# A change to a kernel

A Trainium2 kernel in raw Bass. Each change is traced through the code before it is run; then its result is given, and at the end why.

## The inputs

From the reference program:

~~~python
D_MODEL = 1024
BATCH = 1
SEQ = 1024
DEPTH = 1
DEC_BATCH = 8
DEC_SEQ = 4
PAST_LEN = 8192
PAGE_SIZE = 128
H_A = 4
DV_A = D_MODEL // H_A
DK_A = DV_A // 2
QK_A = H_A * DK_A
CONV_W = 4
H_B = 4
DV_B = D_MODEL // H_B
DK_B = DV_B // 2
QK_B = H_B * DK_B
GLA_RANK = 16
GLA_TAU = 16.0
CHUNK = 64
D_FF = ((8 * D_MODEL // 3 + 255) // 256) * 256
EPS = 1e-6
SPLIT_SIZES = (2 * QK_A, H_A * DV_A, H_A * DV_A, H_A, H_A,
               QK_B, QK_B, H_B * DV_B, H_B * DV_B, GLA_RANK,
               D_MODEL, D_MODEL)
N_IN = 2 * QK_A + 2 * H_A * DV_A + 2 * H_A + 2 * QK_B + 2 * H_B * DV_B + GLA_RANK + 2 * D_MODEL
kernel_name = "hybrid_mlstm_gla_adaln_step"
_drawn_inputs = setup_inputs
def setup_inputs(seed: int = 0) -> dict:
    key = jax.random.key(seed)
    ks = jax.random.split(key, 32)
    nrm = jax.random.normal
    D = D_MODEL
    inp = {}
    inp["x_prompt"] = nrm(ks[0], (BATCH, SEQ, D), jnp.float32)
    inp["x_sample"] = nrm(ks[1], (DEC_BATCH, DEC_SEQ, D), jnp.float32)
    inp["state_conv"] = nrm(ks[2], (DEPTH, DEC_BATCH, CONV_W - 1, 2 * QK_A), jnp.float32)
    inp["state_C"] = 0.1 * nrm(ks[3], (DEPTH, DEC_BATCH, H_A, DK_A, DV_A), jnp.float32)
    inp["state_n"] = nrm(ks[4], (DEPTH, DEC_BATCH, H_A, DK_A), jnp.float32)
    inp["state_m"] = 0.5 * nrm(ks[5], (DEPTH, DEC_BATCH, H_A), jnp.float32)
    inp["state_S"] = (DK_B ** -0.5) * nrm(ks[6], (DEPTH, DEC_BATCH, H_B, DK_B, DV_B), jnp.float32)
    inp["c_prompt"] = nrm(ks[7], (BATCH, D), jnp.float32)
    inp["c_sample"] = nrm(ks[8], (DEC_BATCH, D), jnp.float32)
    inp["g_norm1"] = 1.0 + 0.05 * nrm(ks[9], (DEPTH, D), jnp.float32)
    inp["g_norm2"] = 1.0 + 0.05 * nrm(ks[10], (DEPTH, D), jnp.float32)
    inp["w_ada"] = 0.5 * D ** -0.5 * nrm(ks[11], (DEPTH, D, 6 * D), jnp.float32)
    inp["b_ada"] = 0.02 * nrm(ks[12], (DEPTH, 6 * D), jnp.float32)
    inp["w_in"] = D ** -0.5 * nrm(ks[13], (DEPTH, D, N_IN), jnp.float32)
    inp["conv_w"] = 0.5 * nrm(ks[14], (DEPTH, CONV_W, 2 * QK_A), jnp.float32)
    inp["conv_b"] = 0.02 * nrm(ks[15], (DEPTH, 2 * QK_A), jnp.float32)
    inp["b_igate"] = 0.1 * nrm(ks[16], (DEPTH, H_A), jnp.float32)
    inp["b_fgate"] = jnp.linspace(3.0, 6.0, H_A, dtype=jnp.float32)[None, :] + 0.1 * nrm(ks[17], (DEPTH, H_A), jnp.float32)
    inp["g_head_a"] = 1.0 + 0.05 * nrm(ks[18], (DEPTH, H_A, DV_A), jnp.float32)
    inp["w_alpha"] = GLA_RANK ** -0.5 * nrm(ks[19], (DEPTH, GLA_RANK, QK_B), jnp.float32)
    inp["b_alpha"] = 2.0 + 0.1 * nrm(ks[20], (DEPTH, QK_B), jnp.float32)
    inp["g_head_b"] = 1.0 + 0.05 * nrm(ks[21], (DEPTH, H_B, DV_B), jnp.float32)
    inp["w_out"] = D ** -0.5 * nrm(ks[22], (DEPTH, D, D), jnp.float32)
    inp["w_ffn_gate"] = D ** -0.5 * nrm(ks[23], (DEPTH, D, D_FF), jnp.float32)
    inp["w_ffn_up"] = D ** -0.5 * nrm(ks[24], (DEPTH, D, D_FF), jnp.float32)
    inp["w_ffn_down"] = D_FF ** -0.5 * nrm(ks[25], (DEPTH, D_FF, D), jnp.float32)
    inp["g_final"] = 1.0 + 0.05 * nrm(ks[26], (D,), jnp.float32)
    return inp
def setup_inputs(seed=0):
    import zlib
    import numpy as np
    out = dict(_drawn_inputs(seed))
    spreads = {}
    factors = {'g_head_a': 7.318, 'g_head_b': 5.242, 'g_norm2': 3.851}
    for name, (base, spread) in spreads.items():
        noise = np.random.default_rng([zlib.crc32(name.encode()), seed]).standard_normal(out[name].shape)
        drawn = base * np.exp(spread * noise) if base else spread * noise
        out[name] = __import__('jax').numpy.asarray(drawn.astype(out[name].dtype))
    for name, factor in factors.items():
        out[name] = (out[name] * factor).astype(out[name].dtype)
    return out
~~~

## The kernel

This version passes the check below. Parts that the changes do not touch are left out, as marked.

~~~python
from contextlib import ExitStack
import concourse.bass as bass
from concourse import mybir
F32 = mybir.dt.float32
F32R = mybir.dt.float32r
BF16 = mybir.dt.bfloat16
U8 = mybir.dt.uint8
ALU = mybir.AluOpType
ACT = mybir.ActivationFunctionType
P = 128
D = 1024
KC = D // P
SEQ = 1024
NSEQ, SLEN = 8, 4
NS = NSEQ * SLEN
T = SEQ + NS
NC = SEQ // P
NT = NC + 1
# ... lines 19 to 24 left out
EPS = 1e-6
# ... lines 26 to 28 left out
NPC = 3
PC = T // NPC
NCOND = 1 + NSEQ
# ... lines 32 to 63 left out
class Steps:
    def __init__(self, engine, sem, per=0):
        self.e, self.sem, self.per, self.base, self.n, self.i = engine, sem, per, None, 0, 0
# ... lines 67 to 73 left out
    def did(self, ins):
        ins.then_inc(self.sem, 1)
        self.n += 1
        return self.n
    def link(self, ins):
        self.did(ins)
        self.e.wait_ge(self.sem, self.value())
def bc(ap, n):
    return ap.to_broadcast(list(ap.shape[:-1]) + [n])
def mid(ap, n):
    return ap.unsqueeze(1).to_broadcast([ap.shape[0], n, ap.shape[1]])
def setup_phase(nc, g, a):
    with ExitStack() as ctx:
        sb = lambda n, s, d=F32: ctx.enter_context(nc.sbuf_tensor(n, s, d))
        sem = lambda n: ctx.enter_context(nc.semaphore(n))
        xs = sb("x_rows", [P, NT, D])
        vr = sb("vec_rows", [P, P])
# ... lines 91 to 120 stand in the diff
            @block.sync
            def _(sp):
                def small(dst, src):
                    sp.dma_start(dst, src).then_inc(s_small, 16)
# ... lines 125 to 131 left out
                small(vr[V_AL:NV, :], a["b_alpha"].rearrange("o (r c) -> (o r) c", c=P))
                small(cr[0:1, :], a["c_prompt"])
                small(cr[1:NCOND, :], a["c_sample"])
# ... lines 135 to 147 stand in the diff
                ge = ALU.is_ge
                def keep(v, base, pattern, chan, fill=0.0, op=ge):
                    st.link(pool.affine_select(out=v, in_=v, compare_op=op, fill=fill, base=base,
# ... lines 151 to 174 left out
                st.link(pool.tensor_copy(lmf[:, NL - 1, :], g.ident[:, :]))
                st.link(pool.tensor_copy(g.lmask[:, :, :], lmf[:, :, :]))
# ... lines 177 to 184 stand in the diff
                                       ALU.subtract).then_inc(s_lo, 1)
# ... lines 186 to 192 stand in the diff
                                 g.ident[0:NCOND, 0:NCOND])
                pe.transpose(SMALLB[:, O_N:O_N + NSEQ * H], nr[:, :], g.ident[0:NSEQ * H, 0:NSEQ * H])
                m = NSEQ * (W4 - 1)
                last = None
                for k in range(KC):
                    if O_S + (k + 1) * m > 512:
                        raise ValueError("the small transposes outgrow their bank")
# ... lines 200 to 215 stand in the diff
                        n = P if t < NC else NS
                        last = pe.transpose(bank(u)[:, (t - 4 * q) * P:(t - 4 * q) * P + n], xs[0:n, t, k * P:(k + 1) * P],
                                            g.ident[0:n, 0:n])
# ... lines 219 to 237 stand in the diff
                dve.memset(ssq[:, :], 1.0).then_inc(s_t, 1)
                dve.wait_ge(s_tr, 1)
                dve.tensor_copy(cT[:, :, :], SMALLB[:, O_C:O_N].rearrange("p (k c) -> p k c", c=NCOND)).then_inc(s_trc, 1)
                st.link(dve.tensor_copy(g.vec[:, 0:NV], SMALLB[:, O_V:O_V + NV]))
                dve.tensor_copy(g.n0T[:, :], SMALLB[:, O_N:O_S])
# ... lines 243 to 264 stand in the diff
                    else:
                        v = tmp[:, u % NTMP, 0:NS].rearrange("p (b r) -> p b r", r=SLEN)
# ... lines 267 to 272 stand in the diff
         "L": ["o0", "g0", "o1", "g1"]}
NS_TILES, NW_TILES = len(TILES["S"]), len(TILES["A"])
COLUMN = {("A", "q"): (C_QB, DK), ("A", "k"): (C_KB, DK), ("A", "v"): (C_VB, DV), ("A", "o"): (C_OA, DV), ("A", "g"): (C_GA, DV),
          ("B", "q"): (C_QA, DK), ("B", "k"): (C_KA, DK), ("B", "v"): (C_VA, DV), ("B", "o"): (C_RB, DV), ("B", "g"): (C_GB, DV)}
# ... lines 277 to 283 stand in the diff
    "B": [("sums", 0)] + [(f"level{l}", 4 + 3 * l) for l in range(NL)] + [("keys", 27), ("masked", 28)]
    + [("conv_q", 6), ("taps_q", 8), ("silu_q", 10), ("vt0", 14), ("conv_k", 18), ("taps_k", 20), ("silu_k", 22), ("vt1", 26), ("gate_r0", 30), ("gate_r1", 42)]
# ... lines 286 to 341 left out
def mixer_phase(nc, g, a, loops=True):
    with ExitStack() as ctx:
        sb = lambda n, s, d=F32: ctx.enter_context(nc.sbuf_tensor(n, s, d))
        sem = lambda n: ctx.enter_context(nc.semaphore(n))
        RAW, SPL = 4, 2
        raw = sb("w_raw", [P, RAW, 4, P])
        Wh = sb("w_hi", [P, SPL, 4, P], F32R)
        Wl = sb("w_lo", [P, SPL, 4, P], F32R)
        Q = [sb("q_a", [P, T]), sb("q_b", [P, T])]
        K = [sb("k_a", [P, T]), sb("k_b", [P, T])]
        V = [sb("v_a", [P, NT, VX]), sb("v_b", [P, NT, VX])]
# ... lines 353 to 355 left out
        G = sb("gate", [P, 2, T])
        TG = sb("gate_t", [P, T])
        AT = sb("scores_t", [P, T])
        QD = sb("q_decayed", [P, T])
        KD = sb("k_decayed", [P, NT * P])
        TA = sb("temp_a", [P, T])
        TB = sb("temp_b", [P, T])
        ST = sb("sample_state", [P, NSEQ, VX])
        SS = sb("state", [P, 2, VX])
        M = sb("mix", [P, 2, T])
        HS = sb("sample_heads", [P, VX])
        QM = sb("q_masked", [P, NSEQ, NS])
        rows = sb("gate_rows", [P, T])
        cols = sb("gate_cols", [P, NT, 3 * H])
# ... lines 370 to 378 left out
        ssq = sb("head_ssq", [P, NT])
# ... lines 380 to 385 left out
        s_hi, s_lo, s_used = sem("w_hi_made"), sem("w_lo_made"), sem("w_used")
# ... lines 387 to 390 left out
        s_small, s_init = sem("small_in"), sem("buffers_set")
        s_dve, s_pool = sem("dve_chain"), sem("pool_chain")
        s_r1, s_r2, s_r3, s_rows = sem("rows_x"), sem("rows_exp"), sem("rows_args"), sem("rows_ready")
# ... lines 394 to 399 left out
        s_ms, s_sq, s_hn = sem("head_ms_ready"), sem("head_sqrt"), sem("heads_normed")
        s_gr, s_gate, s_sum = sem("gate_r"), sem("gate_ready"), sem("mixers_summed")
        s_mst = sem("mix_stored")
        s_x, s_nab, s_ln, s_b = sem("alpha_x"), sem("alpha_nab"), sem("alpha_ln"), sem("b_sums")
# ... lines 404 to 419 left out
        def piece(w, i, l, c):
            per = 3 * 2 * NW_TILES
            if w == "S":
                k, j = 3 * l + c, 0
            else:
                k, j = 3 * (NS_TILES + l + (NW_TILES if isB(w) else 0)) + c, i
            return static(j, per, k, 4)
# ... lines 427 to 447 left out
        RB = lambda n: g.ps[4 + n % NRB]
        free = lambda n: s_free[n % NRB]
        PARTS = [(0, 512), (512, 512), (SEQ, NS)]
# ... lines 451 to 470 left out
        with nc.Block() as block:
# ... lines 472 to 685 left out
            def _(act):
# ... lines 687 to 738 left out
                def window(w, i):
# ... lines 740 to 742 left out
                    for x in TIMELINE[w]:
# ... lines 744 to 753 left out
                        if name == "rows":
                            act.wait_ge(s_r1, 1)
# ... lines 756 to 766 stand in the diff
                            act.activation(Z[:, 0:ZO], CV[:, 0:ZO], ACT.Tanh, scale=0.5).then_inc(s_th, 1)
                        elif name in ("vt0", "vt1"):
                            j = int(name[2])
                            dst = V[0 if w in "SB" else 1]
# ... lines 771 to 805 left out
                        elif name in CHAIN or name == "sample_out":
# ... lines 807 to 809 left out
                            dst = v[:, c, 0:vw] if c < NC else HS[0:NS, 0:vw]
# ... lines 811 to 879 left out
            def _(dve):
# ... lines 881 to 1117 left out
                def rows_stage():
                    I, X, LF, B_, MM = M[0:H, 0, :], M[0:H, 1, :], AT[0:H, :], QD[0:H, :], TA[0:H, :]
# ... lines 1120 to 1152 left out
def ffn_phase(nc, g, a, loops=True):
    with ExitStack() as ctx:
        sb = lambda n, s, d=F32: ctx.enter_context(nc.sbuf_tensor(n, s, d))
        sem = lambda n: ctx.enter_context(nc.semaphore(n))
        RING = 4
        raw = sb("f_raw", [P, RING, 4, P])
        Wh = sb("f_hi", [P, RING, 4, P], F32R)
        Wl = sb("f_lo", [P, RING, 4, P], F32R)
        X = sb("x_t", [P, KC, T])
        NXR = 4
        XR = sb("x_tile", [P, NXR, D])
        SQ = sb("squares", [P, T])
        SQT = sb("square", [P, T])
        TH = sb("ffn_tanh", [P, T])
        SG = sb("ffn_silu", [P, T])
# ... lines 1168 to 1174 stand in the diff
        co = AC[0:KEEP, 0:D]
        stn = sb("n_rows_out", [H * NCOND, P])
        fss = sb("final_small", [P, NT, 4])
        OT, GF = XR, SQT
# ... lines 1179 to 1181 left out
        s_hi, s_lo, s_used = sem("f_hi_made"), sem("f_lo_made"), sem("f_used")
        s_piece = sem("f_pieces_full")
        s_pf = [sem(f"f_bank_free{n}") for n in range(4)]
        s_ml, s_xl = [sem(f"mix_loaded{m}") for m in range(KC)], [sem(f"x_row_loaded{m}") for m in range(NXR)]
# ... lines 1186 to 1196 stand in the diff
        w_out = a["w_out"][0].rearrange("(k p) n -> p k n", p=P)
        w_gate = a["w_ffn_gate"][0].rearrange("(k p) n -> p k n", p=P)
# ... lines 1199 to 1204 left out
        class Place:
# ... lines 1206 to 1212 left out
            def half(self, k):
                per, base = self.halves
                s, turns = static(self.j, per, base + k, RING)
                return s, turns, self.j * per + (base + k)
            def piece(self, k):
                per, base = self.pieces
                return static(self.j, per, base + k, 4)
# ... lines 1220 to 1222 left out
        def out_place(n):
            return Place(0, ["out"] * n, None)
# ... lines 1225 to 1241 left out
        def source(kind, b, k):
            if kind == "out":
                return w_out[:, 4 * k:4 * k + 4, bass.ds(b * P, P)]
            if kind == "proj":
                t, h = k // 2, k % 2
                src = w_gate if t % 2 == 0 else w_up
                return src[:, 4 * h:4 * h + 4, bass.ds(b * (2 * P) + (t // 2) * P, P)]
            n0, f = k // 2, k % 2
            rows = w_down[bass.ds(b * (2 * P) + f * P, P), 512 * n0:512 * n0 + 512]
# ... lines 1251 to 1258 left out
        def wait_full(e, kind, pl, k):
# ... lines 1260 to 1265 left out
            else:
                t, c = k // 3, k % 3
                if c == 2:
                    e.wait_ge(s_used, pl.half(2 * t + 1)[2] + 1)
# ... lines 1270 to 1275 stand in the diff
            @block.sync
            def _(sp):
                def load_x(t):
                    n = P if t < NC else NS
                    src = a["x_prompt"][0, t * P:(t + 1) * P, :] if t < NC else a["x_sample"].rearrange("b t d -> (b t) d")
                    sp.dma_start(XR[0:n, t % NXR, :], src).then_inc(s_xl[t % NXR], 16)
# ... lines 1282 to 1291 left out
                def step(kind, b, par, pl):
# ... lines 1293 to 1300 left out
                    for k in range(HALVES[kind]):
                        if kind == "out" and b == 0:
                            continue
                        s, turns, before = pl.half(k)
                        wait(sp, s_lo, before - (RING - 1))
# ... lines 1306 to 1308 left out
                sp.wait_ge(s_hl, KC)
                sp.dma_start(GF[:, 0:D], gf).then_inc(s_gf, 16)
# ... lines 1311 to 1338 stand in the diff
                                last.then_inc(s_used, 1)
                            elif h == 1:
# ... lines 1341 to 1352 stand in the diff
                            sl = []
                            for f in range(2):
                                s, _, before = pl.half(2 * nh + f)
                                pe.wait_ge(s_lo, before + 1)
                                sl.append(s)
                            for r in range(12):
                                n, c = r // 3, r % 3
                                bnk, turns = pl.piece(12 * nh + r)
# ... lines 1361 to 1367 left out
                                    last.then_inc(s_used, 2)
# ... lines 1369 to 1385 stand in the diff
                        last = pe.transpose(MISC[half_][0:KEEP, k * P:(k + 1) * P], g.pk[:, kk, :], g.ident[:, :])
                pe.transpose(MISC[2][0:H * NCOND, 0:P], g.nout[:, :], g.ident[:, :]).then_inc(s_co, 1)
                pe.wait_ge(s_cc, 2)
                for t in range(NT):
                    pe.wait_ge(s_xl[t % NXR], 16 * (t // NXR + 1))
# ... lines 1391 to 1401 left out
                bnk, turns = lastp.piece(23)
                pe.wait_ge(s_pf[bnk], turns + 1)
# ... lines 1404 to 1414 stand in the diff
                def hi(pl, k):
                    s, turns, before = pl.half(k)
                    act.wait_ge(s_w[s], turns * 16 + 16)
                    wait(act, s_used, before - (RING - 1))
                    act.activation(Wh[:, s], raw[:, s], ACT.Copy).then_inc(s_hi, 1)
                def step(kind, b, par, pl):
# ... lines 1421 to 1426 stand in the diff
                            act.wait_ge(s_h, k + 1)
                            act.activation(g.Hh[:, k, :], (SQT, TH, SG)[k % 3][:, :], ACT.Copy).then_inc(s_hh, 1)
# ... lines 1429 to 1439 left out
                def gate(b, f, pl):
                    for c in range(NPC):
                        wait_full(act, "proj", pl, 6 * f + c)
                        bnk, _ = pl.piece(6 * f + c)
                        c0, w = span(c)
                        act.activation(TH[:, c0:c0 + w], g.ps[bnk][:, 0:w], ACT.Tanh, scale=0.5).then_inc(s_th, 1)
                def up(b, f, par, pl):
                    for c in range(NPC):
                        bnk, turns = pl.piece(6 * f + 3 + c)
                        act.wait_ge(s_pf[bnk], turns + 1)
                        c0, w = span(c)
                        act.activation(Ah[:, par, f, c0:c0 + w], AC[:, c0:c0 + w], ACT.Copy).then_inc(s_ah, 1)
                ahead(hi, out_place(0), 0)
                for m in range(KC):
# ... lines 1454 to 1469 stand in the diff
                    s, _, before = pl.half(k)
                    pool.wait_ge(s_hi, before + 1)
                    wait(pool, s_used, before - (RING - 1))
                    pool.tensor_tensor(Wl[:, s], raw[:, s], Wh[:, s].bitcast(F32), ALU.subtract).then_inc(s_lo, 1)
                def squares(n):
                    bnk, turns = out_place(n).piece(2)
                    pool.wait_ge(s_pf[bnk], turns + 1)
                    if n == 0:
                        pool.tensor_tensor(SQ[:, :], X[:, 0, :], X[:, 0, :], ALU.mult).then_inc(s_sq, 1)
                    else:
                        pool.wait_ge(s_sq, n)
                        st.link(pool.tensor_tensor(SQT[:, :], X[:, n, :], X[:, n, :], ALU.mult))
                        pool.tensor_tensor(SQ[:, :], SQ[:, :], SQT[:, :], ALU.add).then_inc(s_sq, 1)
                def step(kind, b, par, pl):
                    if kind == "out":
                        ahead(lo, pl, 1)
# ... lines 1486 to 1492 stand in the diff
                    elif kind == "proj":
# ... lines 1494 to 1506 left out
                st = Steps(pool, s_pool)
                ahead(lo, out_place(0), 0)
                for m in range(KC):
                    if m % 3 != 1:
                        pool.wait_ge(s_mh, m + 1)
                        pool.tensor_tensor(g.Hl[:, m, :], mixed(m).bitcast(F32), g.Hh[:, m, :].bitcast(F32), ALU.subtract).then_inc(s_mlo, 1)
                run(pool, step)
# ... lines 1514 to 1520 stand in the diff
                            if c == NPC - 1:
# ... lines 1522 to 1527 stand in the diff
                        dve.tensor_scalar(small[:, 0, 0:NC], sums[:, 0:NC, 0], 1.0 / D, EPS, ALU.mult, ALU.add)
                        dve.tensor_scalar(small[0:NS, 0, NC:NT], sums[0:NS, NC:NT, 0], 1.0 / D, EPS, ALU.mult, ALU.add).then_inc(s_ms, 1)
                        link(dve.scalar_tensor_tensor(am[:, :, :], g.ada[:, 4 * KC:5 * KC, :], 1.0,
# ... lines 1531 to 1542 stand in the diff
                                dve.wait_ge(s_hl, k - 2)
# ... lines 1544 to 1551 left out
                    elif kind == "proj":
                        for f in range(2):
                            n = b * 6 + 3 * f
                            for c in range(NPC):
                                c0, w = span(c)
                                bnk, _ = pl.piece(6 * f + c)
# ... lines 1558 to 1560 left out
                            for c in range(NPC):
                                c0, w = span(c)
                                bnk, bt = pl.piece(6 * f + 3 + c)
# ... lines 1564 to 1575 left out
                def add_prompt(kind, pl, k, n, c, vec):
                    wait_full(dve, kind, pl, k)
                    bnk, _ = pl.piece(k)
                    c0, w = span(c)
                    m = min(w, SEQ - c0)
                    dve.scalar_tensor_tensor(X[:, n, c0:c0 + m], g.ps[bnk][:, 0:m], g.ada[:, vec + n, 0:1], X[:, n, c0:c0 + m],
                                             ALU.mult, ALU.add).then_inc(s_pf[bnk], 1)
                def samples(kind, pl, k, n, vec, count):
                    wait_full(dve, kind, pl, k)
                    bnk, _ = pl.piece(k)
                    wait(dve, s_stm, count * 2 - 2)
                    dve.tensor_tensor(seqv(stm[:, :]), seqv(g.ps[bnk][:, PC - NS:PC]), bc(g.ada[:, vec + n, 1:NCOND].unsqueeze(2), SLEN),
# ... lines 1588 to 1593 stand in the diff
                for b in range(2):
                    dve.tensor_copy(co[0:KEEP, 512 * b:512 * b + 512], MISC[b][0:KEEP, :])
                dve.tensor_copy(stn[:, :], MISC[2][0:H * NCOND, 0:P]).then_inc(s_cc, 2)
                for t in range(NT):
                    n = P if t < NC else NS
                    for b in range(2):
                        u = 2 * t + b
                        dve.wait_ge(s_xt, u + 1)
                        dve.tensor_copy(X[:, 4 * b:4 * b + 4, t * P:t * P + n],
                                        MISC[u % 4][:, :].rearrange("p (k t) -> p k t", t=P)[:, :, 0:n]).then_inc(s_xe, 1)
                    if t % 3 == 1:
                        dve.wait_ge(s_mh, t + 1)
                        dve.tensor_tensor(g.Hl[:, t, :], mixed(t).bitcast(F32), g.Hh[:, t, :].bitcast(F32), ALU.subtract).then_inc(s_mlv, 1)
# ... lines 1607 to 1625 stand in the diff
    a = dict(a, **outs)
# ... lines 1627 to 1629 left out
    with ExitStack() as ctx:
        sb = lambda n, s, d=F32: ctx.enter_context(nc.sbuf_tensor(n, s, d))
        g.ps = [ctx.enter_context(nc.psum_tensor(f"bank{n}", [P, 512], F32)) for n in range(8)]
        g.Hh = sb("h_hi", [P, KC, T], F32R)
        g.Hl = sb("h_lo", [P, KC, T], F32R)
        g.ident = sb("identity", [P, P])
        g.ones = sb("ones", [P, P])
# ... lines 1637 to 1643 left out
        g.cT = sb("c_t", [P, KC, NCOND])
# ... lines 1645 to 1648 left out
        g.nout = sb("n_out", [P, H * NCOND])
# ... lines 1650 to 1677 left out
~~~

## The check

Each version is built for the chip and then run in the instruction-level simulator with its race detector on. The run must end, and the outputs must be finite and agree with the reference within bounds. A version can fail by a data race, a semaphore race, a deadlock, NaN or inf, wrong values, a read of memory that it has not written, or a refusal by the build. The simulator fills memory that was never written with NaN and refuses most reads of bytes that still belong to an earlier tile. The race detector takes semaphore waits and drains, with what follows from them, as order. Queue order serves between TensorE's matmuls and transposes, except in the row-tile case below; on another engine it does not order a compute instruction's write after an earlier compute instruction's read, whatever the distance. It also counts as data races, when nothing orders them, two engines on one PSUM bank and 32-partition quadrant, reads included; two matmuls from different row tiles of one tiling mode into one bank and quadrant; and two Pool instructions in which different Q7 cores both read or both write the same 16 partitions, the cores being counted from each operand's start partition. A wait on an engine's compute instruction covers its earlier compute instructions. Most reads of SBUF or PSUM bytes last written under another tensor's name are refused, padding included.

## Change 1, to the kernel above

~~~diff
--- before.py
+++ after.py
@@ -91,30 +91,33 @@
         cr = sb("c_rows", [NCOND, D])
         nr = sb("n_rows", [NSEQ * H, DK])
         sr = sb("sconv_rows", [NSEQ * (W4 - 1), D])
-        NW = 3
-        wa = sb("w_ada_ring", [P, NW, KC, 2 * P])
+        NW, KH, NA = 4, 2, 4
+        wa = sb("w_ada_ring", [P, NW, KC // KH, 512])
+        ar = sb("ada_rows", [NCOND, NA * 512])
         lmf = sb("level_masks_f", [P, NL, P])
         cT = g.cT
         am = sb("norm1_mult", [P, KC, NCOND])
         junk = sb("junk", [P, D])
         ssq = sb("ssq", [P, NT])
         rstd = sb("rstd", [P, NT])
-        NTMP = 3
+        NTMP = 4
         tmp = sb("h_tmp", [P, NTMP, 4 * P])
-        s_small, s_x = sem("small_loaded"), sem("x_loaded")
+        s_small, s_x = sem("small_loaded"), [sem(f"x_loaded{t}") for t in range(NT)]
         s_wa = [sem(f"w_ada_loaded{i}") for i in range(NW)]
         s_const, s_pool = sem("constants"), sem("pool_steps")
         s_tr, s_trc = sem("small_transposed"), sem("small_copied")
-        s_adau, s_ada = sem("w_ada_used"), sem("ada_full")
+        s_adau, s_arow, s_ada = sem("w_ada_used"), sem("ada_rows_copied"), sem("ada_turned")
         s_ssq, s_t, s_sqrt, s_xn = sem("ssq_done"), sem("ms_done"), sem("sqrt_done"), sem("x_normed")
         s_dve = sem("dve_steps")
         s_xt = sem("x_transposed")
-        s_ht, s_hi, s_lo = sem("h_affine"), sem("h_hi"), sem("h_lo")
+        s_ht, s_hi, s_lo, s_lov = sem("h_affine"), sem("h_hi"), sem("h_lo"), sem("h_lo_by_vector")
         units = [(k, q) for q in range(3) for k in range(KC)]
         NB = 4
         bank = lambda u: g.ps[u % NB]
         SMALLB, ADAB = g.ps[4], g.ps[5]
         O_V, O_C, O_N, O_S = 0, P, P + KC * NCOND, P + KC * NCOND + NSEQ * H
+        EARLY = (6, 14)
+        GROUPS = [(0, 4), (4, 8), (8, NT)]
         def cols(q):
             return (q * 4 * P, 4 * P) if q < 2 else (SEQ, NS)
         with nc.Block() as block:
@@ -135,13 +138,17 @@
                 small(nr[:, :], a["state_n"].rearrange("o b h d -> (o b h) d"))
                 small(sr[:, :], a["state_conv"].rearrange("o b j c -> (o b j) c"))
                 wsrc = a["w_ada"][0].rearrange("(k p) n -> p k n", p=P)
-                for n in range(KC):
+                for n in range(NA * KH):
                     if n >= NW:
                         sp.wait_ge(s_adau, n - NW + 1)
-                    sp.dma_start(wa[:, n % NW], wsrc[:, :, n * 2 * P:(n + 1) * 2 * P]).then_inc(s_wa[n % NW], 16)
-                    if n == 1:
-                        sp.dma_start(xs[:, 0:NC, :], a["x_prompt"][0].rearrange("(t p) d -> p t d", p=P)).then_inc(s_x, 16)
-                        sp.dma_start(xs[0:NS, NC, :], a["x_sample"].rearrange("b t d -> (b t) d")).then_inc(s_x, 16)
+                    j, h = n // KH, n % KH
+                    src = wsrc[:, h * KC // KH:(h + 1) * KC // KH, j * 512:(j + 1) * 512]
+                    sp.dma_start(wa[:, n % NW], src).then_inc(s_wa[n % NW], 16)
+                for t in range(NT):
+                    if t < NC:
+                        sp.dma_start(xs[:, t, :], a["x_prompt"][0, t * P:(t + 1) * P, :]).then_inc(s_x[t], 16)
+                    else:
+                        sp.dma_start(xs[0:NS, t, :], a["x_sample"].rearrange("b t d -> (b t) d")).then_inc(s_x[t], 16)
             @block.gpsimd
             def _(pool):
                 st = Steps(pool, s_pool)
@@ -177,8 +184,10 @@
                 st.link(pool.memset(g.reset[:, :], 1.0))
                 st.link(pool.memset(g.reset[:, 0:SEQ].rearrange("p (c t) -> p c t", t=P)[:, :, 0:1], 0.0))
                 st.link(pool.memset(g.reset[:, SEQ:T].rearrange("p (b t) -> p b t", t=SLEN)[:, :, 0:1], 0.0))
-                pool.memset(g.nout[:, :], 0.0).then_inc(s_const, 1)
+                pool.memset(g.nout[:, :], 0.0)
                 for u, (k, q) in enumerate(units):
+                    if u % 2:
+                        continue
                     c0, n = cols(q)
                     pool.wait_ge(s_hi, u + 1)
                     pool.tensor_tensor(g.Hl[:, k, c0:c0 + n], tmp[:, u % NTMP, 0:n], g.Hh[:, k, c0:c0 + n].bitcast(F32),
@@ -186,7 +195,7 @@
             @block.tensor
             def _(pe):
                 pe.wait_ge(s_small, 12 * 16)
-                pe.wait_ge(s_const, 2)
+                pe.wait_ge(s_const, 1)
                 pe.transpose(SMALLB[:, O_V:O_V + NV], vr[0:NV, :], g.ident[0:NV, 0:NV])
                 for k in range(KC):
                     pe.transpose(SMALLB[:, O_C + k * NCOND:O_C + (k + 1) * NCOND], cr[:, k * P:(k + 1) * P],
@@ -200,16 +209,23 @@
                     last = pe.transpose(SMALLB[:, O_S + k * m:O_S + (k + 1) * m], sr[:, k * P:(k + 1) * P], g.ident[0:m, 0:m])
                 last.then_inc(s_tr, 1)
                 pe.wait_ge(s_trc, 1)
-                for n in range(2 * KC):
-                    if n % 2 == 0:
-                        pe.wait_ge(s_wa[(n // 2) % NW], 16 * (n // 2 // NW + 1))
-                    for k in range(KC):
-                        last = pe.matmul(ADAB[:, n * NCOND:(n + 1) * NCOND], wa[:, (n // 2) % NW, k, (n % 2) * P:(n % 2 + 1) * P],
-                                         cT[:, k, :], start=(k == 0), stop=(k == KC - 1))
-                    if n % 2:
-                        last.then_inc(s_adau, 1)
-                pe.wait_ge(s_xn, NT)
+                for n in range(NA * KH):
+                    j, h = n // KH, n % KH
+                    pe.wait_ge(s_wa[n % NW], 16 * (n // NW + 1))
+                    if h == 0 and j >= 2:
+                        pe.wait_ge(s_arow, j - 1)
+                    for k in range(KC // KH):
+                        last = pe.matmul(g.ps[6 + j % 2][0:NCOND, :], cT[:, h * KC // KH + k, :], wa[:, n % NW, k, :],
+                                         start=(h == 0 and k == 0), stop=(h == KH - 1 and k == KC // KH - 1))
+                    last.then_inc(s_adau, 1)
+                for j in range(NA):
+                    pe.wait_ge(s_arow, j + 1)
+                    for n in range(4 * j, 4 * j + 4):
+                        last = pe.transpose(ADAB[:, n * NCOND:(n + 1) * NCOND], ar[:, n * P:(n + 1) * P], g.ident[0:NCOND, 0:NCOND])
+                last.then_inc(s_ada, 1)
                 for u, (k, q) in enumerate(units):
+                    if k == 0:
+                        pe.wait_ge(s_xn, GROUPS[q][1])
                     if u >= NB:
                         pe.wait_ge(s_ht, u - NB + 1)
                     for t in range(4 * q, min(4 * q + 4, NT)):
@@ -219,19 +235,28 @@
                     last.then_inc(s_xt, 1)
             @block.scalar
             def _(act):
-                act.wait_ge(s_x, 32)
                 act.wait_ge(s_t, 1)
-                for t in range(NT):
+                def squares(t):
                     n = P if t < NC else NS
                     if t:
                         act.wait_ge(s_ssq, t)
+                    act.wait_ge(s_x[t], 16)
                     act.activation(junk[0:n, :], xs[0:n, t, :], ACT.Square, accum_out=ssq[0:n, t:t + 1]).then_inc(s_ssq, 1)
-                act.wait_ge(s_t, 2)
-                act.activation(rstd[:, :], ssq[:, :], ACT.Sqrt).then_inc(s_sqrt, 1)
+                def root(q):
+                    t0, t1 = GROUPS[q]
+                    act.wait_ge(s_t, q + 2)
+                    act.activation(rstd[:, t0:t1], ssq[:, t0:t1], ACT.Sqrt).then_inc(s_sqrt, 1)
+                for t in range(*GROUPS[0]):
+                    squares(t)
+                root(0)
                 for u, (k, q) in enumerate(units):
+                    if u in EARLY:
+                        root(EARLY.index(u) + 1)
                     c0, n = cols(q)
                     act.wait_ge(s_ht, u + 1)
                     act.activation(g.Hh[:, k, c0:c0 + n], tmp[:, u % NTMP, 0:n], ACT.Copy).then_inc(s_hi, 1)
+                    if u < NT - 4:
+                        squares(4 + u)
             @block.vector
             def _(dve):
                 st = Steps(dve, s_dve)
@@ -243,22 +268,37 @@
                 m = NSEQ * (W4 - 1)
                 dve.tensor_copy(g.sconvT[:, :, :], SMALLB[:, O_S:O_S + KC * m].rearrange("p (k c) -> p k c", c=m))
                 st.link(dve.tensor_scalar(g.vec[:, V_HA:V_AL], g.vec[:, V_HA:V_AL], 0.25, None, ALU.mult))
-                dve.wait_ge(s_ssq, NT)
-                dve.tensor_scalar(ssq[:, :], ssq[:, :], 1.0 / D, EPS, ALU.mult, ALU.add).then_inc(s_t, 1)
-                dve.wait_ge(s_sqrt, 1)
-                st.link(dve.reciprocal(ssq[:, :], rstd[:, :]))
-                for t in range(NT):
-                    n = P if t < NC else NS
-                    dve.tensor_scalar(xs[0:n, t, :], xs[0:n, t, :], ssq[0:n, t:t + 1], None, ALU.mult).then_inc(s_xn, 1)
-                dve.wait_ge(s_adau, KC)
+                for j in range(NA):
+                    dve.wait_ge(s_adau, KH * (j + 1))
+                    dve.tensor_copy(ar[:, j * 512:(j + 1) * 512], g.ps[6 + j % 2][0:NCOND, :]).then_inc(s_arow, 1)
+                dve.wait_ge(s_ada, 1)
                 st.link(dve.tensor_tensor(g.ada[:, 0:2 * KC, :], ADAB[:, 0:2 * KC * NCOND].rearrange("p (n c) -> p n c", c=NCOND),
                                           bc(g.vec[:, 0:2 * KC].unsqueeze(2), NCOND), ALU.add))
                 st.link(dve.scalar_tensor_tensor(am[:, :, :], g.ada[:, KC:2 * KC, :], 1.0,
                                                  bc(g.vec[:, V_G1:V_G1 + KC].unsqueeze(2), NCOND), ALU.add, ALU.mult))
+                def normed(q):
+                    t0, t1 = GROUPS[q]
+                    dve.wait_ge(s_ssq, t1)
+                    dve.tensor_scalar(ssq[:, t0:t1], ssq[:, t0:t1], 1.0 / D, EPS, ALU.mult, ALU.add).then_inc(s_t, 1)
+                    dve.wait_ge(s_sqrt, q + 1)
+                    st.link(dve.reciprocal(ssq[:, t0:t1], rstd[:, t0:t1]))
+                    for t in range(t0, t1):
+                        n = P if t < NC else NS
+                        dve.tensor_scalar(xs[0:n, t, :], xs[0:n, t, :], ssq[0:n, t:t + 1], None, ALU.mult).then_inc(s_xn, 1)
+                def lower(u):
+                    k, q = units[u]
+                    c0, n = cols(q)
+                    dve.wait_ge(s_hi, u + 1)
+                    dve.tensor_tensor(g.Hl[:, k, c0:c0 + n], tmp[:, u % NTMP, 0:n], g.Hh[:, k, c0:c0 + n].bitcast(F32),
+                                      ALU.subtract).then_inc(s_lov, 1)
                 for u, (k, q) in enumerate(units):
+                    if u == 0:
+                        normed(0)
+                    if u in EARLY:
+                        normed(EARLY.index(u) + 1)
                     dve.wait_ge(s_xt, u + 1)
                     if u >= NTMP:
-                        dve.wait_ge(s_lo, u - NTMP + 1)
+                        dve.wait_ge(s_lov if u % 2 else s_lo, (u - NTMP) // 2 + 1)
                     if q < 2:
                         dve.tensor_scalar(tmp[:, u % NTMP, :], bank(u)[:, :], am[:, k, 0:1], g.ada[:, k, 0:1],
                                           ALU.mult, ALU.add).then_inc(s_ht, 1)
@@ -267,6 +307,9 @@
                         st.link(dve.tensor_tensor(v, bank(u)[:, 0:NS].rearrange("p (b r) -> p b r", r=SLEN),
                                                   bc(am[:, k, 1:NCOND].unsqueeze(2), SLEN), ALU.mult))
                         dve.tensor_tensor(v, v, bc(g.ada[:, k, 1:NCOND].unsqueeze(2), SLEN), ALU.add).then_inc(s_ht, 1)
+                    if u >= 2 and u % 2 == 0:
+                        lower(u - 1)
+                lower(len(units) - 1)
 TILES = {"S": ["small", "q", "v0", "k", "v1"],
          "A": ["q", "v0", "k", "v1", "o0", "g0", "o1", "g1"],
          "B": ["q", "v0", "k", "v1", "o0", "g0", "o1", "g1"],
@@ -277,7 +320,7 @@
 CHAIN = [f"chunk{c}" for c in range(NC)]
 SAMPLE = [f"sample{b}" for b in range(NSEQ)]
 AT_SLOT = {
-    "S": [("rows", 6), ("conv_q", 14), ("taps_q", 14), ("silu_q", 17), ("vt0", 19), ("rows_t", 21), ("conv_k", 24), ("taps_k", 24), ("silu_k", 28), ("vt1", 29)],
+    "S": [("rows", 6), ("rows_exp", 13), ("conv_q", 14), ("taps_q", 14), ("silu_q", 17), ("vt0", 19), ("rows_t", 21), ("conv_k", 24), ("taps_k", 24), ("silu_k", 28), ("vt1", 29)],
     "A": [("select", 0), ("decay", 1), ("scores", 4), ("interq", 6), ("keys", 8), ("masked", 9), ("vt0", 14), ("vt1", 26)]
     + [(s, 11 + 2 * n) for n, s in enumerate(CHAIN)] + [("sample_out", 28)] + [(s, 29 + n) for n, s in enumerate(SAMPLE)]
     + [("gate0", 37), ("alpha", 38), ("norm", 39), ("turn0", 44), ("gate1", 47), ("turn1", 47)],
@@ -756,11 +799,13 @@
                             act.activation(TB[0:H, :], TB[0:H, :], ACT.Exp).then_inc(s_r2, 1)
                             act.wait_ge(s_r2, 1)
                             act.activation(TB[0:H, :], TB[0:H, :], ACT.Ln, bias=1.0).then_inc(s_r2, 1)
+                        elif name == "rows_exp":
                             act.wait_ge(s_r3, 1)
                             act.activation(rows[32:32 + H, :], TB[0:H, :], ACT.Exp)
                             act.activation(G[32:32 + H, 0, :], VS[0:H, :], ACT.Exp)
                             act.activation(wcr[:, :], me[:, 3, :], ACT.Exp)
                             act.activation(G[64:64 + H, 0, :], TA[0:H, :], ACT.Exp, scale=-1.0).then_inc(s_rows, 1)
+                            act.wait_ge(s_rows, 1)
                         elif name in ("silu_q", "silu_k"):
                             m = (0 if w == "S" else i * 2 + 2) + (2 if name[-1] == "k" else 1)
                             act.wait_ge(s_cv, m)
@@ -1168,7 +1213,6 @@
         AC = sb("ffn_act", [P, T])
         Ah = sb("act_hi", [P, 2, 2, T], F32R)
         Al = sb("act_lo", [P, 2, 2, T], F32R)
-        RD = sb("rstd_rows", [P, P])
         small = sb("norm_small", [P, 4, NT])
         am = sb("norm2_mult", [P, KC, NCOND])
         stm = sb("sample_temp", [P, NS])
@@ -1186,11 +1230,12 @@
         s_mh, s_mlo, s_mlv = sem("mix_hi"), sem("mix_lo"), sem("mix_lo_by_vector")
         s_xt, s_xe = sem("x_turned"), sem("x_taken")
         s_sq, s_sum, s_ms, s_rt, s_rd, s_rb = sem("squares_summed"), sem("norm2_sums"), sem("norm2_ms"), sem("norm2_sqrt"), sem("norm2_rows"), sem("norm2_bcast")
+        s_sql, s_row, s_rowc = sem("last_squares"), sem("norm2_row"), sem("norm2_row_copied")
         s_h, s_hh, s_hl = sem("h2_ready"), sem("h2_hi"), sem("h2_lo")
         s_th, s_ah, s_al = sem("tanh_ready"), sem("act_hi_made"), sem("act_lo_made")
         s_co, s_cc, s_out = sem("states_turned"), sem("states_copied"), sem("stored")
         s_gf = sem("final_gain")
-        s_y = [sem("y_stored0"), sem("y_stored1")]
+        s_y = [sem(f"y_stored{m}") for m in range(NXR)]
         s_stm = sem("samples_gated")
         s_ft, s_fs, s_fm, s_fr, s_fo = sem("final_turned"), sem("final_ssq"), sem("final_ms"), sem("final_sqrt"), sem("final_rows")
         s_dve, s_pool = sem("f_dve_chain"), sem("f_pool_chain")
@@ -1270,6 +1315,8 @@
                 else:
                     e.wait_ge(s_piece, pl.full(2 * t + c) + 1)
         MISC = g.ps[4:8]
+        ENDB = g.ps[4:8] + g.ps[0:4]
+        NE = len(ENDB) // 2
         PARTS = [(0, 512), (512, 512), (SEQ, NS)]
         seqv = lambda v: v.rearrange("p (b t) -> p b t", t=SLEN)
         with nc.Block() as block:
@@ -1311,28 +1358,30 @@
                 for t in range(NT):
                     sp.wait_ge(s_fo, t + 1)
                     if t < NC:
-                        sp.dma_start(a["y_prompt"][0, t * P:(t + 1) * P, :], OT[:, t % 2, 0:D]).then_inc(s_y[t % 2], 16)
+                        sp.dma_start(a["y_prompt"][0, t * P:(t + 1) * P, :], OT[:, t % NXR, 0:D]).then_inc(s_y[t % NXR], 16)
                     else:
-                        sp.dma_start(a["y_sample"].rearrange("b t d -> (b t) d"), OT[0:NS, t % 2, 0:D]).then_inc(s_y[t % 2], 16)
+                        sp.dma_start(a["y_sample"].rearrange("b t d -> (b t) d"), OT[0:NS, t % NXR, 0:D]).then_inc(s_y[t % NXR], 16)
                 sp.wait_ge(s_out, 16 * 4)
-                for m in range(2):
-                    sp.wait_ge(s_y[m], 16 * ((NT - m + 1) // 2))
+                for m in range(NXR):
+                    sp.wait_ge(s_y[m], 16 * len(range(m, NT, NXR)))
             @block.tensor
             def _(pe):
-                def tile3(pl, k, t, rhs_hi, rhs_lo, mix=False):
+                def tile3(pl, t, mix=False, first=False):
                     for h in range(2):
                         s, _, before = pl.half(2 * t + h)
                         pe.wait_ge(s_lo, before + 1)
                         if mix:
                             pe.wait_ge(s_mlo, len([m for m in range(4 * h + 4) if m % 3 != 1]))
                             pe.wait_ge(s_mlv, len([m for m in range(4 * h + 4) if m % 3 == 1]))
+                        if first:
+                            pe.wait_ge(s_hl, 4 * h + 4)
                         for c in range(NPC):
                             bnk, turns = pl.piece(3 * t + c)
                             if h == 0:
                                 wait(pe, s_pf[bnk], turns)
                             c0, n = span(c)
                             for kk in range(4):
-                                for m, (x, y) in enumerate(((Wh, rhs_hi), (Wh, rhs_lo), (Wl, rhs_hi))):
+                                for m, (x, y) in enumerate(((Wh, g.Hh), (Wh, g.Hl), (Wl, g.Hh))):
                                     last = pe.matmul(g.ps[bnk][:, 0:n], x[:, s, kk, :], y[:, 4 * h + kk, c0:c0 + n],
                                                      start=(h == 0 and kk == 0 and m == 0), stop=(h == 1 and kk == 3 and m == 2))
                             if c == NPC - 1:
@@ -1341,12 +1390,10 @@
                                 last.then_inc(s_piece, 1)
                 def step(kind, b, par, pl):
                     if kind == "out":
-                        tile3(pl, 0, 0, g.Hh, g.Hl, mix=(b == 0))
+                        tile3(pl, 0, mix=(b == 0))
                     elif kind == "proj":
-                        if isinstance(b, int) and b == 0:
-                            pe.wait_ge(s_hl, KC)
                         for t in range(4):
-                            tile3(pl, 0, t, g.Hh, g.Hl)
+                            tile3(pl, t, first=(t == 0 and isinstance(b, int) and b == 0))
                     elif kind == "down":
                         pe.wait_ge(s_al, b * 6 + 6)
                         for nh in range(2):
@@ -1369,17 +1416,21 @@
                                 else:
                                     last.then_inc(s_piece, 1)
                     elif kind == "norm2":
-                        pe.wait_ge(s_sq, KC)
+                        pe.wait_ge(s_sq, KC - 1)
+                        pe.wait_ge(s_sql, 1)
                         pe.wait_ge(s_xe, 2 * NT)
+                        for b, (c0, m) in enumerate(PARTS):
+                            pe.matmul(MISC[b][0:1, 0:m], g.ones[:, 0:1], SQ[:, c0:c0 + m], start=True, stop=False)
+                            pe.matmul(MISC[b][0:1, 0:m], g.ones[:, 0:1], SG[:, c0:c0 + m], start=False, stop=True).then_inc(s_row, 1)
+                        pe.wait_ge(s_rowc, len(PARTS))
                         for t in range(NT):
                             n = P if t < NC else NS
-                            last = pe.matmul(MISC[3][0:n, 64 + 2 * t:65 + 2 * t], SQ[:, t * P:t * P + n], g.ones[:, 0:1], start=True, stop=True)
+                            last = pe.transpose(MISC[3][0:n, 64 + 2 * t:65 + 2 * t], TH[0:1, t * P:t * P + n], g.ident[0:1, 0:1])
                         last.then_inc(s_sum, 1)
-                        for t in range(NT):
-                            pe.wait_ge(s_rd, t + 1)
-                            n = P if t < NC else NS
-                            dst = MISC[t // 4][:, (t % 4) * P:(t % 4) * P + n]
-                            pe.matmul(dst, RD[0:n, :], g.ident[0:n, 0:n], start=True, stop=True).then_inc(s_rb, 1)
+                        pe.wait_ge(s_rd, 1)
+                        for b, (c0, m) in enumerate(PARTS):
+                            n = P if b < 2 else NS
+                            pe.matmul(MISC[b][:, 0:m], g.ones[0:n, :], SQ[0:n, c0:c0 + m], start=True, stop=True).then_inc(s_rb, 1)
                 for half_ in range(2):
                     for k in range(4):
                         kk = 4 * half_ + k
@@ -1404,11 +1455,10 @@
                 for t in range(NT):
                     n = P if t < NC else NS
                     for b in range(2):
-                        u = 2 * t + b
-                        if u >= 4:
-                            pe.wait_ge(s_fo, (u - 4) // 2 + 1)
+                        if t >= NE and b == 0:
+                            pe.wait_ge(s_fo, t - NE + 1)
                         for k in range(4):
-                            last = pe.transpose(MISC[u % 4][0:n, k * P:(k + 1) * P], X[:, 4 * b + k, t * P:t * P + n], g.ident[:, :])
+                            last = pe.transpose(ENDB[2 * (t % NE) + b][0:n, k * P:(k + 1) * P], X[:, 4 * b + k, t * P:t * P + n], g.ident[:, :])
                         last.then_inc(s_ft, 1)
             @block.scalar
             def _(act):
@@ -1421,6 +1471,9 @@
                     if kind == "out":
                         ahead(hi, pl, 1)
                     elif kind == "norm2":
+                        for b, (c0, m) in enumerate(PARTS):
+                            act.wait_ge(s_row, b + 1)
+                            act.activation(TH[0:1, c0:c0 + m], MISC[b][0:1, 0:m], ACT.Copy).then_inc(s_rowc, 1)
                         act.wait_ge(s_ms, 1)
                         act.activation(small[:, 1, :], small[:, 0, :], ACT.Sqrt).then_inc(s_rt, 1)
                         for k in range(KC):
@@ -1454,16 +1507,18 @@
                     act.wait_ge(s_ml[m], 16)
                     act.activation(g.Hh[:, m, :], mixed(m).bitcast(F32), ACT.Copy).then_inc(s_mh, 1)
                 run(act, step)
-                for t in range(NT):
+                for t in range(NT + 1):
                     n = P if t < NC else NS
                     for b in range(2):
-                        act.wait_ge(s_ft, 2 * t + b + 1)
-                        if 2 * t + b:
-                            act.wait_ge(s_fs, 2 * t + b)
-                        act.activation(TH[0:n, 0:512], MISC[(2 * t + b) % 4][0:n, :], ACT.Square,
-                                       accum_out=fss[0:n, t, b:b + 1]).then_inc(s_fs, 1)
-                    act.wait_ge(s_fm, t + 1)
-                    act.activation(fss[:, t, 2:3], fss[:, t, 2:3], ACT.Sqrt).then_inc(s_fr, 1)
+                        if t < NT:
+                            act.wait_ge(s_ft, 2 * t + b + 1)
+                            if 2 * t + b:
+                                act.wait_ge(s_fs, 2 * t + b)
+                            act.activation(TH[0:n, 0:512], ENDB[2 * (t % NE) + b][0:n, :], ACT.Square,
+                                           accum_out=fss[0:n, t, b:b + 1]).then_inc(s_fs, 1)
+                    if t:
+                        act.wait_ge(s_fm, t)
+                        act.activation(fss[:, t - 1, 2:3], fss[:, t - 1, 2:3], ACT.Sqrt).then_inc(s_fr, 1)
             @block.gpsimd
             def _(pool):
                 def lo(pl, k):
@@ -1486,7 +1541,6 @@
                         if b:
                             squares(b - 1)
                     elif kind == "norm2":
-                        squares(KC - 1)
                         for k in range(KC):
                             pool.wait_ge(s_hh, k + 1)
                             pool.tensor_tensor(g.Hl[:, k, :], (SQT, TH, SG)[k % 3][:, :], g.Hh[:, k, :].bitcast(F32), ALU.subtract).then_inc(s_hl, 1)
@@ -1514,7 +1568,7 @@
             @block.vector
             def _(dve):
                 st = Steps(dve, s_dve)
-                link = st.link
+                link, did = st.link, st.did
                 def step(kind, b, par, pl):
                     if kind == "out":
                         for c in range(NPC):
@@ -1522,6 +1576,7 @@
                                 samples("out", pl, c, b, 2 * KC, b + 1)
                             add_prompt("out", pl, c, b, c, 2 * KC)
                     elif kind == "norm2":
+                        dve.tensor_tensor(SG[:, :], X[:, KC - 1, :], X[:, KC - 1, :], ALU.mult).then_inc(s_sql, 1)
                         dve.wait_ge(s_out, 16 * 4)
                         dve.wait_ge(s_sum, 1)
                         sums = MISC[3][:, 64:64 + 2 * NT].rearrange("p (t o) -> p t o", o=2)
@@ -1531,12 +1586,10 @@
                                                       bc(g.vec[:, V_G2:V_G2 + KC].unsqueeze(2), NCOND), ALU.add, ALU.mult))
                         dve.wait_ge(s_rt, 1)
                         link(dve.reciprocal(small[:, 2, :], small[:, 1, :]))
-                        for t in range(NT):
-                            if t:
-                                dve.wait_ge(s_rb, t)
-                            dve.tensor_scalar(RD[:, :], g.ones[:, :], small[:, 2, t:t + 1], None, ALU.mult).then_inc(s_rd, 1)
-                        dve.wait_ge(s_rb, NT)
-                        dve.wait_ge(s_sq, KC)
+                        did(dve.tensor_tensor(SQ[:, 0:SEQ].rearrange("p (c t) -> p c t", t=P), mid(g.ident[:, :], NC),
+                                              bc(small[:, 2, 0:NC].unsqueeze(2), P), ALU.mult))
+                        dve.tensor_scalar(SQ[0:NS, SEQ:T], g.ident[0:NS, 0:NS], small[0:NS, 2, NC:NT], None, ALU.mult).then_inc(s_rd, 1)
+                        dve.wait_ge(s_rb, len(PARTS))
                         for k in range(KC):
                             t = (SQT, TH, SG)[k % 3]
                             if k >= 3:
@@ -1588,6 +1641,16 @@
                                       ALU.mult).then_inc(s_stm, 1)
                     dve.wait_ge(s_stm, count * 2 - 1)
                     dve.tensor_tensor(X[:, n, SEQ:T], X[:, n, SEQ:T], stm[:, :], ALU.add).then_inc(s_stm, 1)
+                def rows_out(t):
+                    n = P if t < NC else NS
+                    dve.wait_ge(s_fr, t + 1)
+                    link(dve.reciprocal(fss[:, t, 3:4], fss[:, t, 2:3]))
+                    if t >= NXR:
+                        dve.wait_ge(s_y[t % NXR], 16 * (t // NXR))
+                    for b in range(2):
+                        ins = dve.scalar_tensor_tensor(OT[0:n, t % NXR, 512 * b:512 * b + 512], ENDB[2 * (t % NE) + b][0:n, :], fss[0:n, t, 3:4],
+                                                       GF[0:n, 512 * b:512 * b + 512], ALU.mult, ALU.mult)
+                    ins.then_inc(s_fo, 1)
                 dve.memset(small[:, 0, :], 1.0)
                 dve.memset(fss[:, :, :], 1.0)
                 dve.wait_ge(s_co, 1)
@@ -1607,19 +1670,14 @@
                 dve.wait_ge(s_xe, 2 * NT)
                 run(dve, step)
                 dve.wait_ge(s_gf, 16)
-                for t in range(NT):
-                    n = P if t < NC else NS
-                    dve.wait_ge(s_fs, 2 * t + 2)
-                    link(dve.tensor_tensor(fss[0:n, t, 2:3], fss[0:n, t, 0:1], fss[0:n, t, 1:2], ALU.add))
-                    dve.tensor_scalar(fss[:, t, 2:3], fss[:, t, 2:3], 1.0 / D, EPS, ALU.mult, ALU.add).then_inc(s_fm, 1)
-                    dve.wait_ge(s_fr, t + 1)
-                    link(dve.reciprocal(fss[:, t, 3:4], fss[:, t, 2:3]))
-                    if t >= 2:
-                        dve.wait_ge(s_y[t % 2], 16 * (t // 2))
-                    for b in range(2):
-                        ins = dve.scalar_tensor_tensor(OT[0:n, t % 2, 512 * b:512 * b + 512], MISC[(2 * t + b) % 4][0:n, :], fss[0:n, t, 3:4],
-                                                       GF[0:n, 512 * b:512 * b + 512], ALU.mult, ALU.mult)
-                    ins.then_inc(s_fo, 1)
+                for t in range(NT + 1):
+                    if t < NT:
+                        n = P if t < NC else NS
+                        dve.wait_ge(s_fs, 2 * t + 2)
+                        link(dve.tensor_tensor(fss[0:n, t, 2:3], fss[0:n, t, 0:1], fss[0:n, t, 1:2], ALU.add))
+                        dve.tensor_scalar(fss[:, t, 2:3], fss[:, t, 2:3], 1.0 / D, EPS, ALU.mult, ALU.add).then_inc(s_fm, 1)
+                    if t:
+                        rows_out(t - 1)
 class Shared:
     pass
 def build(nc, a, outs, loops=True):
~~~

### Trace

1. Hunks in order.
 - Setup buffers: `wa` becomes 4 slots of [4, 512]; `ar` is new; `NTMP` 3 to 4; `s_x` is one semaphore per tile; `s_arow` and `s_lov` are new; `EARLY` and `GROUPS` are added.
 - Setup SP: 8 half-slabs of w_ada, then 9 x tiles.
 - Setup Pool: the `s_const` increment on `nout` goes; only even units make `Hl`.
 - Setup PE: `s_const` 1; ada as rows in banks 6 and 7, turned into bank 5; `s_xn` per group.
 - Setup ACT and DVE: squares, root and `normed` per group; `lower` does odd units.
 - Mixer: `rows_exp` split off at slot 13.
 - FFN declarations: `RD` dropped; `s_sql`, `s_row`, `s_rowc`; `s_y` per XR slot; `ENDB` of 8 banks.
 - FFN PE: `tile3` waits `s_hl` in halves; norm2 sums as rows, then turned, and a broadcast by a diagonal.
 - FFN ACT, Pool, DVE: row copies into `TH`; `squares(KC - 1)` moves from Pool to DVE as `SG`; the final stage is skewed by one tile.

2. w_ada ring. n = 0..3 fill the slots freely. n = 4 waits `s_adau` 1, n = 7 waits 4. PE waits `16 * (n // NW + 1)`, 16 then 32, and a reload follows PE's use of the slot. Slices are k 0:4 and 4:8, columns 512j. Output [9, 512] fp32 is exactly one bank. j = 2 reuses bank 6 after `s_arow` 1, j = 3 bank 7 after 2. DVE copies at `s_adau` 2, 4, 6, 8. No wait here needs x, so SP reaches the x loads. The 16 transposes fill 144 columns of bank 5, and DVE reads after `s_ada` 1. Closed.

3. Does `s_const` 1 still cover `ident`? The other increment is in omitted lines, and the old wait of 2 requires one to exist; its position is not visible. `nout` is not read by this block's printed lines.

4. Groups. `normed(0)` waits `s_ssq` 4 and raises `s_t` to 2; `root(0)` waits 2. At u = 6 DVE waits `s_ssq` 8: ACT ran `squares(7)` after copy 3. `root(1)` waits `s_t` 3, which `normed(1)` supplies, and stands before ACT's wait for `s_ht` 7. At u = 14 the values are `s_ssq` 9, `s_t` 4, `s_sqrt` 3. PE at u = 8 needs `s_xn` 8, produced at DVE's u = 6. No cycle. Scaling of xs follows the squares through `s_ssq`, and the rows above NS in column 8 of `ssq` hold the memset 1.0.

5. Is tmp reused too early? u = 4 waits `s_lo` 1 (unit 0), u = 5 waits `s_lov` 1 (unit 1, lowered at u = 2), u = 23 waits `s_lov` 10 (unit 19, lowered at u = 20). ACT's reads are covered, since each lower waits `s_hi`. `lower(23)` follows the loop, so all 24 units of `Hl` are written. Closed.

6. Mixer. `rows_exp` in ACT still waits `s_r3` before reading. Its consumers and the timeline builder are omitted; the printed lines show no conflict.

7. norm2 values. Pool gives `s_sq` 7 from squares 0..6. PE adds `ones`ᵀSQ and `ones`ᵀSG into MISC[0..2], row 0, start then stop. ACT copies each bank after its own `s_row`; PE waits `s_rowc` 3, then turns TH[0:1] into MISC[3] columns 64 + 2t. DVE forms the root and writes a diagonal into SQ. PE's old SQ reads precede `s_sum`, so the overwrite is ordered. `ones[0:n]` times the diagonal gives rstd on every partition. `did` without a wait is enough there, because `s_rd` on the later instruction covers the first. TH, SG and SQT are rewritten only after `s_rb` 3. The arithmetic and banks close.

8. Who orders the input of the new `SG` product? The instruction is `dve.tensor_tensor(SG[:, :], X[:, KC - 1, :], X[:, KC - 1, :], ALU.mult).then_inc(s_sql, 1)`, the first line of DVE's norm2 step. The previous DVE step is "out" with b = 7: c = 0 and 1 `add_prompt`, then at c = 2 `samples`, then `add_prompt`. The last call writes `X[:, 7, 704:1024]` (span start 704, m = min(352, 320) = 320) and increments only `s_pf[bnk]`. The sample part `X[:, 7, 1024:1056]` is written just before and increments `s_stm` to 16.

9. Does any DVE wait stand between those writes and the read? The norm2 branch has the product first; `dve.wait_ge(s_out, 16 * 4)` and `dve.wait_ge(s_sum, 1)` come after it. The last wait before the final write is `wait_full`, on PE's pieces; PE filled piece 23 without needing that write. `samples` waits `s_stm` 15 before writing X, never 16 afterwards within this step. So the producers' own semaphores go unobserved by DVE.

10. Can queue order serve? The Trainium skill's VectorE page says that the drain after a DVE op is not a visibility fence: a same-engine read of what the previous op just wrote was measured stale in the tail without a semaphore. The check grants queue order to TensorE only. Here the writer is the immediately preceding DVE op, so no distance can help. The removed Pool call did this right: `squares` waits `s_pf[bnk]` for `turns + 1` of piece 2, which covered both the last write and the earlier ones. The move to DVE left that wait behind. The `run` helper is omitted, but the printed steps carry their own waits. This is an unordered read after write on X.

11. `tile3` with `first`: h = 0 waits `s_hl` 4, h = 1 waits 8. Pool raises `s_hl` in k order after `s_hh`, so both Hh and Hl are covered; proj banks 0..3 are apart from norm2's 4..7. Closed.

12. Final stage. Tile t uses ENDB 2(t mod 4) and the next; t = 2 takes banks 0 and 1, after the wait on piece 23, whose DVE release covers the earlier reads. t = 4 waits `s_fo` 1, t = 8 waits 5. ACT at t = 1 does both squares, then root 0 after `s_fm` 1; DVE at t = 1 computes the mean, then `rows_out(0)` after `s_fr` 1; at t = 9 only root 8 and `rows_out(8)` remain. DVE reads tile t-1's banks while ACT reads tile t or a later one, never four ahead before `s_fo`. OT slots wait 16 at t = 4 and 32 at t = 8; SP ends on 48, 32, 32, 32. Closed.

13. Weighing: the setup pipeline, norm2 arithmetic and skewed tail close on their waits; the two unseen spots, `s_const` and `rows_exp`, show no fault. The unguarded read in step 8 is present on every schedule. The forecast is a data race on `X[:, 7, :]` between VectorE's last `add_prompt` (and `samples`) writes and the new `SG` product.

Verdict before the run: it fails with a data race (chance of passing: 10 in 100).

### Result

The version failed with a data race.

~~~text
RaceCondition: Single-core race (core 0)
READ(x_t) without proper synchronization with prior op WRITE(x_t) which is DVE instruction #825, but this READ is only synchronized with DVE instructions through #824.
Prior Instruction I-11521 : DVE TensorTensor wait:S[samples_gated]>=15 out=[dt.float32@x_t_set+8416:[[8448, 128], [1, 32]]] in=[dt.float32@x_t_set+8416:[[8448, 128], [1, 32]], dt.float32@sample_temp_set:[[32, 128], [1, 32]]] op=AluOpType.add  update:S[samples_gated]++1
Current Instruction I-11524 : DVE TensorTensor out=[dt.float32@ffn_silu_set:[[1056, 128], [1, 1056]]] in=[dt.float32@x_t_set+7392:[[8448, 128], [1, 1056]], dt.float32@x_t_set+7392:[[8448, 128], [1, 1056]]] op=AluOpType.mult  update:S[last_squares]++1
~~~

## Trying a fix

Step 8 of the trace found this fault: the message's DVE #825 is the `samples` add under `samples_gated` 15, and I-11524 is the `last_squares` product, synchronized only through #824. The repair needs a DVE wait covering both that add and the following `add_prompt`, whose `s_pf` increment comes later.

~~~diff
--- before.py
+++ after.py
@@ -1577,4 +1577,6 @@
                             add_prompt("out", pl, c, b, c, 2 * KC)
                     elif kind == "norm2":
+                        bnk, turns = out_place(KC - 1).piece(2)
+                        dve.wait_ge(s_pf[bnk], turns + 1)
                         dve.tensor_tensor(SG[:, :], X[:, KC - 1, :], X[:, KC - 1, :], ALU.mult).then_inc(s_sql, 1)
                         dve.wait_ge(s_out, 16 * 4)
~~~

Piece 23 lies in bank 3 with five earlier turns, so the wait asks for 6, which the last `add_prompt` supplies. That covers the `samples` add and the two earlier prompt writes. The increment precedes the wait in DVE's queue, so no deadlock arises. The remaining risk is a later fault hidden by this one in norm2 or the skewed tail, whose waits close on paper. Chance of passing: 88 in 100.

The patched version passed the check.

The run confirms that one wait on bank 3's count of 6 suffices: it covers the last `add_prompt` and, with it, the `samples` add before it. That bank and count follow from `Place.piece` and from `static`, whose body is left out; the expression is the one that the removed Pool call used. The patch cures the fault. It gives up only the overlap of the product with VectorE's own last write; no hunk is undone. The pass holds for the simulator, not for a chip, where the patched version was not run, and no hunk was tested alone.

## Why change 1 failed

The rule comes from the message and the stated check: outside TensorE, queue order does not make a read of an earlier write by the same engine safe, and a wait on an engine's compute instruction covers its earlier compute instructions.

In the earlier kernel this square was Pool's `squares(KC - 1)`, protected by `pool.wait_ge(s_pf[bnk], turns + 1)`.

Harm on a chip is unclear and not run: the Trainium skill's VectorE page measured stale same-engine reads, but says one intervening DVE op removed them, and `add_prompt` stands between this pair. Nothing stands between the last `add_prompt` and the product, so that observation does not clear this second pair; the product reads columns 0 to 703 before it reaches the columns that `add_prompt` wrote, and the measurement does not show whether they would still be stale then.

The trace in hindsight. Steps 8 and 9 decided it: they name the `samples` write, the count it raises and the wait that stops one short.

Step 10's "Here the writer is the immediately preceding DVE op" holds for the last `add_prompt` write, but not for the reported pair, whose writer is followed by `add_prompt` before the read. By the stated check the `add_prompt` write is unordered as well, though the message does not report it, and the patched version orders both.

Step 7 misnames an engine in "DVE forms the root": ScalarE takes the root by `act.activation(small[:, 1, :], small[:, 0, :], ACT.Sqrt)`, and VectorE takes the mean before it and the reciprocal after it. The orderings that step checks are unaffected.

Step 3 (`s_const`) and step 6 (`rows_exp`) rested on left-out lines; the patched version keeps both changes and passes, which settles those doubts for the simulator.

To carry over. When an instruction moves to the engine that wrote its input, and that engine is not TensorE, it still needs order after those writes: a wait that covers the last of them, directly or through another engine, or a drain. Find the semaphore and value that the last write raises, and check that something before the read waits for it or for what follows from it.
